# A change to a kernel

A Trainium2 kernel in Tile for eight cores. Each change is traced through the code before it is run; then its result is given, and at the end why.

## The inputs

From the reference program:

~~~python
D_MODEL = 1024
BATCH = 1
SEQ = 256
DEPTH = 2
CHUNK = 64
HEAD_DIM = 64
A_HEADS = 8
A_WIDTH = A_HEADS * HEAD_DIM
A_LEFT_CHUNKS = 8
A_BAND = (A_LEFT_CHUNKS + 1) * CHUNK
REL_CLIP = 256
POOL_WINDOWS = (2, 4, 8, 16)
POOL_GROUPS = 4
POOL_GROUP_DIM = 128
B_WIDTH = POOL_GROUPS * POOL_GROUP_DIM
C_HEADS = 4
C_QK_WIDTH = C_HEADS * 2 * HEAD_DIM
C_V_DIM = 2 * HEAD_DIM
C_WIDTH = C_HEADS * C_V_DIM
Q_BLOCK = 128
ROPE_THETA = 500000.0
ROPE_DIM = HEAD_DIM // 4
N_BRANCH = 3
IN_SIZES = [A_WIDTH] * 3 + [B_WIDTH] + [C_QK_WIDTH] * 2 + [C_WIDTH] + [D_MODEL] * N_BRANCH
D_IN = sum(IN_SIZES)
N_EXPERTS = 64
TOP_K = 8
N_GROUPS = 8
TOPK_GROUPS = 4
EXPERT_DIM = 256
ROUTED_SCALE = 2.5
DISPATCH_BLOCK = 128
DN_ALPHA = (2 * DEPTH) ** 0.25
DN_BETA = (8 * DEPTH) ** -0.25
LN_EPS = 1e-5
RMS_EPS = 1e-5
kernel_name = "hybrid_chunk_causal_moe_trunk"
_drawn_inputs = setup_float32
def setup_float32(seed: int = 0) -> dict:
    key = jax.random.key(0)
    ks = jax.random.split(key, 24)
    L, D, E, F = DEPTH, D_MODEL, N_EXPERTS, EXPERT_DIM
    def nrm(k, shape, scale):
        return jax.random.normal(k, shape, jnp.float32) * scale
    return {
        "x": nrm(ks[0], (BATCH, SEQ, D), 1.0),
        "w_in": nrm(ks[1], (L, D, D_IN), D ** -0.5),
        "rel_bias": nrm(ks[2], (L, A_HEADS, 2 * REL_CLIP + 1), 0.2),
        "pool_w": nrm(ks[3], (L, POOL_GROUPS, POOL_GROUP_DIM, POOL_GROUP_DIM), POOL_GROUP_DIM ** -0.5),
        "pool_scale": 1.0 + nrm(ks[4], (L, B_WIDTH), 0.05),
        "lambda_q1": nrm(ks[5], (L, HEAD_DIM), 0.1),
        "lambda_k1": nrm(ks[6], (L, HEAD_DIM), 0.1),
        "lambda_q2": nrm(ks[7], (L, HEAD_DIM), 0.1),
        "lambda_k2": nrm(ks[8], (L, HEAD_DIM), 0.1),
        "subln_g": 1.0 + nrm(ks[9], (L, C_V_DIM), 0.05),
        "w_branch_a": nrm(ks[10], (L, A_WIDTH, D), A_WIDTH ** -0.5),
        "w_branch_b": nrm(ks[11], (L, B_WIDTH, D), B_WIDTH ** -0.5),
        "w_branch_c": nrm(ks[12], (L, C_WIDTH, D), C_WIDTH ** -0.5),
        "w_out": nrm(ks[13], (L, D, D), D ** -0.5 * DN_BETA),
        "ln1_g": 1.0 + nrm(ks[14], (L, D), 0.05),
        "ln1_b": nrm(ks[15], (L, D), 0.02),
        "router_w": nrm(ks[16], (L, D, E), D ** -0.5),
        "router_bias": nrm(ks[17], (L, E), 0.01),
        "expert_w_gate_up": nrm(ks[18], (L, E, D, 2 * F), D ** -0.5),
        "expert_w_down": nrm(ks[19], (L, E, F, D), F ** -0.5 * DN_BETA),
        "shared_w_gate_up": nrm(ks[20], (L, D, 2 * F), D ** -0.5),
        "shared_w_down": nrm(ks[21], (L, F, D), F ** -0.5 * DN_BETA),
        "ln2_g": 1.0 + nrm(ks[22], (L, D), 0.05),
        "ln2_b": nrm(ks[23], (L, D), 0.02),
    }
def setup_float32(seed=0):
    import zlib
    import numpy as np
    out = dict(_drawn_inputs(seed))
    spreads = {}
    factors = {}
    for name, (base, spread) in spreads.items():
        noise = np.random.default_rng([zlib.crc32(name.encode()), seed]).standard_normal(out[name].shape)
        drawn = base * np.exp(spread * noise) if base else spread * noise
        out[name] = __import__('jax').numpy.asarray(drawn.astype(out[name].dtype))
    for name, factor in factors.items():
        out[name] = (out[name] * factor).astype(out[name].dtype)
    return out
def setup_inputs():
    return {k: jnp.asarray(v).astype(jnp.bfloat16) for k, v in setup_float32(0).items()}
~~~

## The kernel

This version passes the check below. Parts that the changes do not touch are left out, as marked.

~~~python
import numpy as np
import concourse.bass as bass
from concourse import mybir
BF = mybir.dt.bfloat16
F16 = mybir.dt.float16
F32 = mybir.dt.float32
ALU = mybir.AluOpType
ACT = mybir.ActivationFunctionType
AX = mybir.AxisListType
ALL = ("core_a", "core_b", "hbm")
GROUPS = [list(range(8))]
CAP = 4.9
ALPHA = 4 ** 0.25
NEG = -60000.0
def input_shard_spec():
    return {
        "rel_bias": (None, ("core_b", "hbm"), None),
        "pool_w": (None, ("core_a", "core_b"), None, None),
        "pool_scale": (None, ("core_a", "core_b")),
        "w_branch_a": (None, None, ALL),
        "w_branch_b": (None, None, ALL),
        "w_branch_c": (None, None, ALL),
        "expert_w_gate_up": (None, ALL, None, None),
        "expert_w_down": (None, ALL, None, None),
        "shared_w_down": (None, ALL, None),
    }
# ... lines 27 to 73 left out
def kernel(tc, ins, outs):
    import contextlib
    with contextlib.ExitStack() as st:
        st.enter_context(tc.manual_schedule())
        _Kernel(tc, ins, outs, st).run()
class _Kernel:
    def __init__(self, tc, ins, outs, st):
        self.tc, self.ins, self.outs, self.nc = tc, ins, outs, tc.nc
        self.pool = st.enter_context(tc.sbuf_pool(name="sb", bufs=1))
        self.wp = st.enter_context(tc.sbuf_pool(name="wp", bufs=1))
        self.ep = st.enter_context(tc.sbuf_pool(name="ep", bufs=8))
        self.wk = st.enter_context(tc.sbuf_pool(name="wk", bufs=1))
        self.psum = st.enter_context(tc.psum_pool(name="ps", bufs=8))
        self.hist = []
        self.gate = None
        self.turn = 0
    def bank(self, name, dt=F32):
        return self.psum.tile([128, 512 if dt == F32 else 1024], dt, tag="b", name=name)
    def after(self, inst, prev, why):
        self.tc.add_manual_dep(inst, prev.name, mybir.DependencyInfo(mybir.DependencyClass.Sync, mybir.DependencyReason.DATA), reason=why)
# ... lines 94 to 110 left out
    def load_wz(self, l, depth, between=None):
        wz = self.wp.tile([128, 8, 896], BF, name="wz", tag="wz")
# ... lines 113 to 115 left out
        def part(cols):
            for base, off, o in cols:
                self.load(wz[:, :, o:o + 128], src[:, :, bass.ds(off + base, 128)], depth)
# ... lines 119 to 123 left out
    def load_bias(self, l, G, depth):
        for h in range(2):
            rb = self.ins["rel_bias"][l, h]
            for i in range(2):
                self.load(G[:, h, i, :], bass.AP(tensor=rb.tensor, offset=rb.offset + 1 + 128 * i, ap=[[1, 128], [1, 256]]), depth)
    def load_mixer_a(self, l, depth, G=None):
        wp, ins, load = self.wp, self.ins, self.load
        d = {}
        if G is None:
            G = wp.tile([128, 2, 2, 256], BF, name="G", tag="G")
            self.load_bias(l, G, depth)
        d["G"] = G
        pw = d["pw"] = wp.tile([128, 128], BF, name="pw", tag="pw")
        load(pw[:], ins["pool_w"][l, 0], depth)
        psc = d["psc"] = wp.tile([128, 1], BF, name="psc", tag="psc")
        load(psc[:], ins["pool_scale"][l].rearrange("(d o) -> d o", o=1), depth)
        sg = d["sg"] = wp.tile([128, 1], BF, name="sg", tag="sg")
        load(sg[:], ins["subln_g"][l].rearrange("(d o) -> d o", o=1), depth)
        return d
    def load_mixer_b(self, l, d, depth):
        wp, ins, load = self.wp, self.ins, self.load
        wa = d["wa"] = wp.tile([128, 4, 128], BF, name="wa", tag="wa")
        wb = d["wb"] = wp.tile([128, 4, 128], BF, name="wb", tag="wb")
        wc = d["wc"] = wp.tile([128, 4, 128], BF, name="wc", tag="wc")
        load(wa[:], ins["w_branch_a"][l].rearrange("(r p) c -> p r c", p=128), depth)
        load(wb[:], ins["w_branch_b"][l].rearrange("(r p) c -> p r c", p=128), depth)
        def rest():
            load(wc[:], ins["w_branch_c"][l].rearrange("(r p) c -> p r c", p=128), depth)
# ... lines 152 to 154 left out
        if l == 0:
            wo = d["wo"] = self.wk.tile([128, 1024], BF, name="wo0", tag="fd")
            load(wo[:], ins["w_out"][l, bass.ds(self.pid * 128, 128), :], depth)
    def load_wo(self, l, d, depth):
        wo = d["wo"] = self.wp.tile([128, 8, 1024], BF, name="wo", tag="wo")
        s = self.ins["w_out"][l].rearrange("(r p) c -> p r c", p=128)
        for r in range(0, 8, 2):
            self.load(wo[:, r:r + 2, :], s[:, r:r + 2, :], depth)
    def load_router(self, l, d, depth):
        wp, ins, load = self.wp, self.ins, self.load
        rw = d["rw"] = wp.tile([128, 8, 64], BF, name="rw", tag="rw")
        load(rw[:], ins["router_w"][l].rearrange("(k p) c -> p k c", p=128), depth)
        rbb = d["rbb"] = wp.tile([32, 64], BF, name="rbb", tag="rbb")
        load(rbb[:], ins["router_bias"][l].partition_broadcast(32), depth)
    def load_shared(self, l, d, depth):
        wp, ins, load = self.wp, self.ins, self.load
        wsg = d["wsg"] = wp.tile([128, 8, 64], BF, name="wsg", tag="wsg")
        ssrc = ins["shared_w_gate_up"][l].rearrange("(k p) c -> p k c", p=128)
        for u in range(2):
            load(wsg[:, :, 32 * u:32 * u + 32], ssrc[:, :, bass.ds(self.pid * 32 + 256 * u, 32)], depth)
        wsd = d["wsd"] = wp.tile([32, 1024], BF, name="wsd", tag="wsd")
        load(wsd[:], ins["shared_w_down"][l], depth)
    def expert_parts(self, l, experts):
        def parts():
            for p in range(4):
                for e in (2 * p, 2 * p + 1):
                    s = self.ins["expert_w_gate_up"][l, e].rearrange("(k p) c -> p k c", p=128)
                    gu = experts[e][0] = self.ep.tile([128, 8, 512], BF, name="gu", tag="gu")
                    for h in range(2):
                        self.load(gu[:, 4 * h:4 * h + 4, :], s[:, 4 * h:4 * h + 4, :])
                        yield
                for e in (2 * p, 2 * p + 1):
                    experts[e][1] = self.ep.tile([128, 2, 1024], BF, name="dn", tag="dn")
                    self.load(experts[e][1][:], self.ins["expert_w_down"][l, e].rearrange("(k p) c -> p k c", p=128))
                    yield
        it, done = parts(), [0]
        def upto(n):
            while done[0] < min(n, 24):
                next(it)
                done[0] += 1
        return upto
    def layer_norm(self, t32, l, which, outs):
        nc, wk, V, mm = self.nc, self.wk, self.nc.vector, self.nc.tensor.matmul
        mv = self.mv
        jk = wk.tile([128, 256], F16, name="jk2", tag="at")
# ... lines 200 to 206 left out
        var = wk.tile([128, 1], F32, name="var", tag="var")
        V.tensor_scalar(out=var[:], in0=pm[:, 0:1], scalar1=pm[:, 2:3], scalar2=pm[:, 1:2], op0=ALU.mult, op1=ALU.add)
        rstd = wk.tile([128, 1], F32, name="rstd", tag="rstd")
        nc.gpsimd.tensor_tensor(out=rstd[:], in0=var[:], in1=self.mhalf[:], op=ALU.pow)
        u = wk.tile([128, 256], F32, name="u", tag="u")
        V.scalar_tensor_tensor(out=u[:], in0=t32[:], scalar=pm[:, 0:1], in1=self.lnb[:, l, 2 * which, :], op0=ALU.subtract, op1=ALU.mult)
        for o in outs:
            V.scalar_tensor_tensor(out=o[:], in0=u[:], scalar=rstd[:], in1=self.lnb[:, l, 2 * which + 1, :], op0=ALU.mult, op1=ALU.add)
    def warm(self, n):
        b = self.bank("warm")
        for _ in range(n):
            g = self.nc.tensor.matmul(b[:], lhsT=self.zero[:, 0:128], rhs=self.zero[:], start=True, stop=True)
        return g.ins
    def collective(self, outs, sems=1):
        self.turn = 1 - self.turn
        return self.tc.collective(replica_groups=GROUPS, shared_outs=outs, sems=sems, stream=self.turn)
    def run(self):
        nc, tc, ins, pool, wk, bank = self.nc, self.tc, self.ins, self.pool, self.wk, self.bank
        V, S, mm = nc.vector, nc.scalar, nc.tensor.matmul
# ... lines 226 to 234 left out
        self.zero = pool.tile([128, 512], F16, name="zero")
# ... lines 236 to 238 left out
        xin = [wk.tile([128, 1024], BF, name=f"xin{i}", tag="ysl", bufs=2) for i in range(2)]
        identb = pool.tile([128, 128], BF, name="identb")
        tab = pool.tile([128, common.shape[1]], F16, name="tab")
        ptab = pool.tile([128, per.shape[2]], F16, name="ptab")
        xres0 = pool.tile([128, 256], BF, name="xres0")
        lamin = pool.tile([1, 4, 2, 64], BF, name="lamin")
        lnp = wk.tile([4, 2, 4, 256], BF, name="lnp", tag="ysb")
# ... lines 246 to 250 left out
        G0 = self.wp.tile([128, 2, 2, 256], BF, name="G", tag="G")
        wz, more = self.load_wz(0, 0, lambda: self.load_bias(0, G0, 0))
        mix = self.load_mixer_a(0, 0, G0)
# ... lines 254 to 264 left out
        more_experts = self.expert_parts(0, experts)
# ... lines 266 to 275 left out
        cut["ones"] = pool.tile([128, 128], F16, name="ones")[:]
        V.memset(cut["ones"], 1.0)
        flag = pool.tile([128, 4], F32, name="flag")
        identa = pool.tile([128, 128], F16, name="identa")[:]
        one32 = pool.tile([1, 128], F32, name="one32")
        V.memset(one32[:], 1.0)
        mv = self.mv = pool.tile([128, 3], F32, name="mv")
        mhalf = self.mhalf = pool.tile([128, 1], F32, name="mhalf")
        V.memset(mhalf[:], -0.5)
        epsv = self.epsv = pool.tile([128, 3], F32, name="epsv")
        V.memset(epsv[:], 0.0)
        V.memset(epsv[:, 1:2], 256e-5)
        xTc = wk.tile([128, 8, 256], BF, name="xT0", tag="xc")
# ... lines 289 to 297 left out
        lnb = self.lnb = pool.tile([128, 2, 4, 256], BF, name="lnb")
        lamv = pool.tile([128, 2], F32, name="lamv")
        vm = pool.tile([128, 2, 2, 128], F16, name="vm")
        blk32 = self.blk32 = pool.tile([128, 128], F32, name="blk32")
        sel4b = pool.tile([4, 128], BF, name="sel4b")
        LAM0 = [0.8 - 0.6 * float(np.exp(-0.3 * l)) for l in range(2)]
        P = nc.gpsimd
        lp = wk.tile([1, 2, 2, 64], F32, name="lp", tag="th", bufs=2)
        ls = pool.tile([1, 2, 2], F32, name="ls")
        ld = pool.tile([1, 2], F32, name="ld")
        def setup_lambda(step):
            if step == 0:
                V.tensor_tensor(out=lp[:], in0=lamin[:, 0:4:2], in1=lamin[:, 1:4:2], op=ALU.mult)
                V.tensor_reduce(out=ls[:], in_=lp[:], axis=AX.X, op=ALU.add)
                S.activation(ls[:], ls[:], ACT.Exp)
                V.tensor_sub(ld[:], ls[:, 0, :], ls[:, 1, :])
                for l in range(2):
                    P.tensor_copy(vm[:, l, 0, 0:64], cut["ones"][:, 0:64])
                    P.tensor_scalar_mul(vm[:, l, 0, 64:128], cut["ones"][:, 0:64], flag[:, 1:2])
            elif step == 1:
                pl = bank("pl")
                mm(pl[:, 0:2], lhsT=one32[:], rhs=ld[:], start=True, stop=True)
                return lambda: S.copy(lamv[:], pl[:, 0:2])
            else:
                l = step - 2
                P.tensor_scalar(out=lamv[:, l:l + 1], in0=lamv[:, l:l + 1], scalar1=LAM0[l], scalar2=flag[:, 3:4], op0=ALU.add, op1=ALU.mult)
                P.tensor_scalar_add(lamv[:, l:l + 1], lamv[:, l:l + 1], flag[:, 0:1])
                P.tensor_scalar(out=vm[:, l, 1, 0:64], in0=cut["ones"][:, 0:64], scalar1=lamv[:, l:l + 1], scalar2=flag[:, 1:2], op0=ALU.mult, op1=ALU.mult)
                P.tensor_scalar_mul(vm[:, l, 1, 64:128], cut["ones"][:, 0:64], lamv[:, l:l + 1])
        def setup_tables():
            V.tensor_copy(blk32[:], cut["blk"])
            V.tensor_copy(sel4b[:], cut["sel4"][0:4, :])
        def setup_params():
            pbs = []
            for l in range(2):
                for a in range(2):
                    pb = bank("pb")
                    mm(pb[:], lhsT=sel4b[:], rhs=lnp[:, l, 2 * a:2 * a + 2, :], start=True, stop=True)
                    pbs.append((lnb[:, l, 2 * a:2 * a + 2, :].rearrange("p a f -> p (a f)"), pb))
            return lambda: [S.copy(o, pb[:]) for o, pb in pbs]
        V.tensor_copy(flag[:], ptab[:, 768:772])
        V.tensor_scalar_mul(identa, ident, flag[:, 0:1])
        slot_q = lambda c: (c % 2) * 4 + c // 2
        xres = xres0
        xT = None
        for l in range(2):
            if l == 0:
                moving = lambda c: xTc[:, c, :]
                r3 = lambda ap: ap
            else:
                moving = lambda c: xT[:, :, slot_q(c), :]
                r3 = lambda ap: ap.rearrange("p (r t) -> p r t", t=32)
                xTc = wk.tile([128, 8, 256], F16, name="xTc", tag="xc")
                for a in range(2):
                    (V.tensor_copy if a else nc.gpsimd.tensor_copy)(xTc[:].rearrange("p (j a) (r t) -> p a r j t", a=2, r=8)[:, a], xT[:, :, 4 * a:4 * a + 4, :])
            Y = wk.tile([128, 8, 384], F16, name="Y", tag="rx", bufs=2)
            with self.collective([Y[:]]) as cc:
                mt = wk.tile([128, 4096], F16, name="mt", tag="mt")
# ... lines 356 to 360 left out
                msg = wk.tile([128, 384], F16, name="msg", tag="msg")
# ... lines 362 to 364 left out
                if l:
                    more_experts(3)
                kc = wk.tile([128, 256], F16, name="kc", tag="kc")
                S.copy(kc[:], bk[:, 0:256])
                qc = wk.tile([128, 256], F16, name="qc", tag="qc")
                if not l:
                    self.warm(3)
                for k in range(8):
                    mm(r3(bq[:, 0:256]), lhsT=wz[:, k, 0:128], rhs=moving(k), start=k == 0, stop=k == 7)
                    if k == 5:
                        mm(bp_[:, 0:256], lhsT=cut["perm"], rhs=kc[:], start=True, stop=True)
                S.mul(qc[:], bq[:, 0:256], 0.125)
                kr = wk.tile([128, 256], F16, name="kr", tag="kr")
                k1 = wk.tile([128, 256], F16, name="k1", tag="k1")
                qr = wk.tile([128, 256], F16, name="qr", tag="qr")
                q1 = wk.tile([128, 256], F16, name="q1", tag="q1")
                V.tensor_mul(kr[:], kc[:], cos)
                V.tensor_mul(k1[:], bp_[:, 0:256], sin)
                V.tensor_add(kr[:], kr[:], k1[:])
                V.tensor_mul(qr[:], qc[:], cos)
                def perm_q():
                    mm(bp_[:, 256:512], lhsT=cut["perm"], rhs=qc[:], start=True, stop=True)
                def project_values(part=(0, 1), hook=None, hook_at=1):
                    for i in part:
                        bv = bank("bv")
                        for k in range(8):
                            mm(bv[:, 0:256], lhsT=xTc[:, k, 128 * i:128 * i + 128], rhs=wz[:, k, 256:512], start=k == 0, stop=k == 7)
                            if k == hook_at and hook is not None:
                                hook()
                        S.copy(vt[:, i, :], bv[:, 0:256])
                        nc.gpsimd.tensor_tensor(out=vh[:, i], in0=vt[:, i, 0:128].unsqueeze(1).to_broadcast([128, 2, 128]), in1=vm[:, l], op=ALU.mult)
                def score():
                    V.tensor_mul(q1[:], bp_[:, 256:512], sin)
                    V.tensor_add(qr[:], qr[:], q1[:])
                    G = mix["G"]
                    sc_ = [bank(f"s{h}") for h in range(2)]
                    for h in range(2):
                        for i in (1, 0):
                            n = 128 * (i + 1)
                            dst = sc_[h][:, 128 * i:128 * i + n]
                            mm(dst, lhsT=qr[64 * h:64 * h + 64, 128 * i:128 * i + 128], rhs=kr[64 * h:64 * h + 64, 0:n], start=True, stop=False)
                            lo = 256 - n
                            mm(dst, lhsT=identa, rhs=G[:, h, i, lo:256][:, ::-1], start=False, stop=False)
                            mm(sc_[h][:, 128 * i + n - 64:128 * i + n], lhsT=cut["mrow"][0:1, 0:128], rhs=cut["mrow"][0:1, 128:192], start=False, stop=True)
                    return sc_
                nmx = wk.tile([128, 2, 2], F32, name="nmx", tag="nmx")
                sm = wk.tile([128, 2, 2], F32, name="sm", tag="sm")
                rs = wk.tile([128, 2, 2], F32, name="rs", tag="rs")
                def softmax(sc_):
                    for h in range(2):
                        for i in (1, 0):
                            n = 128 * (i + 1)
                            src = sc_[h][:, 128 * i:128 * i + n]
                            V.tensor_reduce(out=nmx[:, h, i:i + 1], in_=src, axis=AX.X, op=ALU.max, negate=True)
                            S.activation(pA[:, h, 128 * i:128 * i + n], src, ACT.Exp, bias=nmx[:, h, i:i + 1], accum_out=sm[:, h, i:i + 1])
                    for h in range(2):
                        V.reciprocal(rs[:, h], sm[:, h])
                        for i in (1, 0):
                            n = 128 * (i + 1)
                            V.tensor_scalar_mul(pA[:, h, 128 * i:128 * i + n], pA[:, h, 128 * i:128 * i + n], rs[:, h, i:i + 1])
                def pool_mix():
                    pmx = bank("pmx")
                    for i in range(2):
                        mm(pmx[:, 0:128], lhsT=vt[:, i, 128:256], rhs=mg[:, 128 * i:128 * i + 128], start=i == 0, stop=i == 1)
                    mx = wk.tile([128, 128], F16, name="mx", tag="mx")
                    S.copy(mx[:], pmx[:, 0:128])
                    return mx
                if l:
                    project_values((0,), perm_q)
                    box = []
                    def attend():
                        box.append(score())
                        softmax(box[0])
                    project_values((1,), attend, 3)
                else:
                    self.warm(2)
                    perm_q()
                    self.warm(4)
                    sc_ = score()
                    setup_lambda(0)
                    lam_copy = setup_lambda(1)
                    self.warm(2)
                    softmax(sc_)
                    lam_copy()
                    setup_lambda(2)
                    project_values()
                last_gate = [None]
                def gates(b):
                    bg = bank("bg")
                    for k in range(8):
                        last_gate[0] = mm(r3(bg[:, 0:256]), lhsT=wz[:, k, 512 + 128 * b:640 + 128 * b], rhs=moving(k), start=k == 0, stop=k == 7)
                    return lambda: S.activation(gt[:, b, :], bg[:, 0:256], ACT.Tanh, scale=0.5)
                late = [gates(0)] if l else []
                mx = pool_mix()
                for h in range(2):
                    pt = bank("ptP", F16)
                    for n in range(3):
                        nc.tensor.transpose(pt[:, n * 128:n * 128 + 128], pA[:, h, n * 128:n * 128 + 128], ident)
                    (V.tensor_copy if h else S.copy)(pT[:, h], pt[:, 0:384])
                oC = bank("oC")
                V.memset(oC[:].rearrange("p (i d) -> p i d", i=2)[:, :, 128:129], (128 * 1e-5) ** 0.5)
# ... lines 466 to 470 left out
                pyb = bank("pyb")
                mm(pyb[:, 0:128], lhsT=mix["pw"][:], rhs=mx[:], start=True, stop=True)
                jk = wk.tile([128, 129], F16, name="jk", tag="jk")
                ms = wk.tile([128, 2], F32, name="ms", tag="ms")
# ... lines 475 to 477 left out
                sg32 = wk.tile([128, 1], F32, name="sg32", tag="sg32")
                V.tensor_scalar(out=sg32[:], in0=mix["sg"][:], scalar1=1.0 - LAM0[l], scalar2=flag[:, 1:2], op0=ALU.mult, op1=ALU.mult)
                V.tensor_scalar_add(sg32[:], sg32[:], flag[:, 0:1])
                psc32 = wk.tile([128, 1], F32, name="psc32", tag="psc32")
                V.tensor_copy(psc32[:], mix["psc"][:])
                V.tensor_scalar_mul(msg[:, 256:384], pyb[:, 0:128], psc32[:])
                on = wk.tile([128, 2, 128], F16, name="on", tag="on")
                S.mul(on[:, 0, :], oC[:, 0:128], ms[:, 0:1])
                V.tensor_scalar_mul(on[:, 1, :], oC[:, 256:384], ms[:, 1:2])
                self.warm(5)
                poT = bank("poT", F16)
                for i in range(2):
# ... lines 490 to 492 left out
                for b in range(l, 3):
                    late.append(gates(b))
                    if b == l:
                        self.gate = last_gate[0].ins
                        more_experts(5 if l else 4)
                for f in late:
                    f()
# ... lines 500 to 502 left out
                xa = wk.tile([128, 256], F32, name="xa", tag="xa")
                V.tensor_scalar_mul(xa[:], xres[:], ALPHA)
                if l:
                    self.warm(2)
                cc.wait_inc(cc.sems[0], inc, acquire=[Y[:]])
            part_out = l == 0
            if part_out:
                hr = wk.tile([128, 8, 256], F16, name="hr", tag="rx", bufs=2)
            else:
                hr = wk.tile([128, 8, 32], F16, name="M", tag="M", bufs=1)
            with self.collective([hr[:]]) as cc:
                bA, bB, bC = bank("bA"), bank("bB"), bank("bC")
                for r in range(4):
                    mm(bA[:, 0:256], lhsT=mix["wa"][:, r, :], rhs=Y[:, r, 0:256], start=r == 0, stop=r == 3)
                for r in range(4):
                    mm(bB[:, 0:256].rearrange("p (a t) -> p a t", a=2), lhsT=mix["wb"][:, r, :], rhs=Y[:, 2 * r:2 * r + 2, 256:384], start=r == 0, stop=r == 3)
                for r in range(4):
                    mm(bC[:, 0:256], lhsT=mix["wc"][:, r, :], rhs=Y[:, 4 + r, 0:256], start=r == 0, stop=r == 3)
                for b, bk in enumerate((bA, bB, bC)):
                    V.scalar_tensor_tensor(out=ma[:, b, :], in0=gt[:, b, :], scalar=1.0, in1=bk[:, 0:256], op0=ALU.add, op1=ALU.mult)
                    if b == 1:
                        V.tensor_add(ma[:, 0, :], ma[:, 0, :], ma[:, 1, :])
                if part_out:
                    finish_params = setup_params()
                else:
                    self.warm(7)
                mg_ = wk.tile([128, 256], F16, name="mgd", tag="mgd")
                gm_ = V.tensor_add(mg_[:], ma[:, 0, :], ma[:, 2, :])
                if part_out:
                    hsb = wk.tile([128, 2, 1024], F16, name="hsb", tag="ysb")
                    tot = 0
                    for i in range(2):
                        for n in range(2):
                            bo = bank("bo")
                            mm(bo[:], lhsT=mg_[:, i::2], rhs=mix["wo"][:, 512 * n:512 * n + 512], start=True, stop=True)
                            (S.copy if n else V.tensor_copy)(hsb[:, i, 512 * n:512 * n + 512], bo[:])
                        tot += cc.remote_dma_broadcast_einops(hr[64 * i:64 * i + 64], hsb[:, i, :], remote_sem=cc.sems[0],
                                                              rearrange="R (S t) (j f) -> S (j t) R f", sizes=dict(t=16, j=4))
                    finish_params()
                    g = self.warm(5)
                else:
                    tot = cc.remote_dma_broadcast_einops(hr[:], mg_[:], remote_sem=cc.sems[0], rearrange="R p (S t) -> S p R t")
                    g = gm_.ins
                self.gate = g
                more_experts(8 if l else 7)
                cc.wait_inc(cc.sems[0], tot, acquire=[hr[:]])
            x1t = wk.tile([128, 2, 1024], F16, name="x1t", tag="rx", bufs=2)
            wtok = wk.tile([128, 2, 8], F16, name="wtok", tag="wtok")
            with self.collective([x1t[:], wtok[:]], sems=2) as cc:
                bh = bank("bh")
                for r in range(8):
                    if part_out:
                        mm(bh[:, 0:256], lhsT=cut["q2"], rhs=hr[:, r, :], start=r == 0, stop=r == 7)
                    else:
                        for j in range(4):
                            mm(bh[32 * j:32 * j + 32, 0:256], lhsT=hr[:, r, :], rhs=mix["wo"][:, r, 256 * j:256 * j + 256], start=r == 0, stop=r == 7, tile_position=(0, 32 * j))
                t1 = wk.tile([128, 256], F32, name="t1", tag="t")
                V.scalar_tensor_tensor(out=t1[:], in0=bh[:, 0:256], scalar=0.5, in1=xa[:], op0=ALU.mult, op1=ALU.add, accum_out=mv[:, 0:1])
                x1 = wk.tile([128, 256], F32, name="x1", tag="x1")
                x1h = wk.tile([128, 256], F16, name="x1h", tag="x16")
# ... lines 563 to 566 left out
                rbh = wk.tile([32, 64], F32, name="rbh", tag="rbh")
                nc.gpsimd.tensor_scalar_add(rbh[:], mix["rbb"][:], 0.5)
                x1l = wk.tile([128, 256], F16, name="x1l", tag="x1l")
                gx = V.tensor_sub(x1l[:], x1[:], x1h[:])
                ptx = bank("ptx", F16)
                x32 = wk.tile([128, 2, 256], F16, name="x32", tag="x32")
                blg = bank("blg")
                for n, part in enumerate((x1h, x1l)):
                    for a in range(2):
                        nc.tensor.transpose(ptx[:, 256 * n + a * 128:256 * n + (a + 1) * 128], part[:, a * 128:(a + 1) * 128], ident)
                    (V.tensor_copy if n else S.copy)(x32[:, n, :], ptx[:, 256 * n:256 * n + 256])
                    for c in range(8):
                        s = slot_q(c)
                        mm(blg[0:32, 0:64], lhsT=x32[:, n, 32 * s:32 * s + 32], rhs=mix["rw"][:, c, :], start=n + c == 0, stop=n + c == 8)
                self.gate = gx.ins
                more_experts(10)
                rth = wk.tile([32, 64], F32, name="rth", tag="rth")
                S.activation(rth[:], blg[0:32, 0:64], ACT.Tanh, scale=0.5)
                ch = wk.tile([32, 64], F32, name="ch", tag="ch")
                V.scalar_tensor_tensor(out=ch[:], in0=rth[:], scalar=0.5, in1=rbh[:], op0=ALU.mult, op1=ALU.add)
                sc = wk.tile([32, 64], F32, name="sc", tag="sc")
                nc.gpsimd.tensor_scalar(out=sc[:], in0=rth[:], scalar1=0.5, scalar2=0.5, op0=ALU.mult, op1=ALU.add)
                g8 = wk.tile([32, 8, 8], F32, name="g8", tag="g8")
                for g in range(8):
                    V.max(out=g8[:, g, :], in_=ch[:, 8 * g:8 * g + 8])
                gs = wk.tile([32, 8], F32, name="gs", tag="gs")
                V.tensor_add(gs[:], g8[:, :, 0], g8[:, :, 1])
                gm = wk.tile([32, 8], F32, name="gm", tag="gm")
                V.max(out=gm[:], in_=gs[:])
                pen = wk.tile([32, 8], F32, name="pen", tag="pen")
                V.tensor_scalar(out=pen[:], in0=gs[:], scalar1=gm[:, 3:4], scalar2=1.0, op0=ALU.is_ge, op1=ALU.subtract)
                mk = wk.tile([32, 64], F32, name="mk", tag="mk")
                V.scalar_tensor_tensor(out=mk[:].rearrange("p (g e) -> p g e", g=8), in0=pen[:].unsqueeze(2).to_broadcast([32, 8, 8]), scalar=1e30,
                                       in1=ch[:].rearrange("p (g e) -> p g e", g=8), op0=ALU.mult, op1=ALU.add)
                t8 = wk.tile([32, 8], F32, name="t8", tag="t8")
                g = V.max(out=t8[:], in_=mk[:])
                ws = wk.tile([32, 64], F32, name="ws", tag="ws")
                wsum = wk.tile([32, 1], F32, name="wsum", tag="wsum")
                V.scalar_tensor_tensor(out=ws[:], in0=mk[:], scalar=t8[:, 7:8], in1=sc[:], op0=ALU.is_ge, op1=ALU.mult, accum_out=wsum[:])
                V.reciprocal(wsum[:], wsum[:])
                self.gate = g.ins
                more_experts(99)
                w16 = wk.tile([32, 64], F16, name="w16", tag="w16")
                V.tensor_scalar(out=w16[:], in0=ws[:], scalar1=wsum[:], scalar2=1.25, op0=ALU.mult, op1=ALU.mult)
                self.warm(1)
                totw = 0
                for i in range(2):
# ... lines 614 to 616 left out
            yr = wk.tile([128, 8, 256], F16, name="yr", tag="rx", bufs=2)
            with self.collective([yr[:]]) as cc:
                xTs = wk.tile([128, 8, 2, 128], F16, name="xTs", tag="xc")
                for h in range(2):
# ... lines 621 to 624 left out
                    S.copy(xTs[:, 4 * h:4 * h + 4].rearrange("p c i t -> p (c i t)"), pt[:])
                self.warm(3)
                mov1 = lambda c: xTs[:, c].rearrange("p i t -> p (i t)")
                bs = bank("bs")
                for c in range(8):
                    mm(bs[0:64, 0:256], lhsT=mix["wsg"][:, c, :], rhs=mov1(c), start=c == 0, stop=c == 7)
                ths = wk.tile([32, 256], F32, name="ths", tag="u")
                S.activation(ths[:], bs[0:32, 0:256], ACT.Tanh, scale=0.5)
                us = wk.tile([32, 256], F32, name="us", tag="xa")
                S.mul(us[:], bs[32:64, 0:256], 0.5)
                hs = wk.tile([32, 2, 128], F16, name="hs", tag="hs")
                self.warm(4)
                msk = wk.tile([128, 2, 8], F16, name="msk", tag="msk")
                g = V.tensor_single_scalar(out=msk[:], in_=wtok[:], scalar=0.0, op=ALU.is_gt)
                w32 = wk.tile([128, 2, 8], F32, name="w32", tag="w32")
                nc.gpsimd.tensor_copy(w32[:], wtok[:])
                bp = bank("bp")
                mm(bp[:, 0:8], lhsT=cut["tri"], rhs=msk[:, 0, :], start=True, stop=True)
                mm(bp[:, 8:16], lhsT=cut["tri"], rhs=msk[:, 1, :], start=True, stop=False)
                mm(bp[:, 8:16], lhsT=cut["ones"], rhs=msk[:, 0, :], start=False, stop=True)
                mm(bp[:, 16:24], lhsT=cut["ones"], rhs=msk[:, 0, :], start=True, stop=False)
                mm(bp[:, 16:24], lhsT=cut["ones"], rhs=msk[:, 1, :], start=False, stop=True)
                yb = [bank(f"yb{n}") for n in range(4)]
                posm = wk.tile([128, 2, 8], F32, name="posm", tag="posm")
                V.scalar_tensor_tensor(out=posm[:], in0=bp[:, 0:16].rearrange("p (i e) -> p i e", i=2), scalar=1.0, in1=msk[:], op0=ALU.add, op1=ALU.mult)
                sels, selws, xgs, ups, ysls = {}, {}, {}, {}, {}
                mo = wk.tile([128, 4096], F16, name="mo", tag="mt")
                def sel_stage(p):
                    sel = mo[:, 2048 + 256 * p:2304 + 256 * p].rearrange("p (i s) -> p i s", i=2)
                    for i in range(2):
                        for q in range(2):
                            e = 2 * p + q
                            V.tensor_scalar(out=sel[:, i, 64 * q:64 * q + 64], in0=cut["iota"], scalar1=posm[:, i, e:e + 1], scalar2=None, op0=ALU.is_equal)
                    sels[p] = sel
                def selw_stage(p):
                    sel = mo[:, 3072 + 256 * p:3328 + 256 * p].rearrange("p (i s) -> p i s", i=2)
                    for i in range(2):
                        for q in range(2):
                            e = 2 * p + q
                            nc.gpsimd.tensor_scalar(out=sel[:, i, 64 * q:64 * q + 64], in0=sels[p][:, i, 64 * q:64 * q + 64], scalar1=w32[:, i, e:e + 1], scalar2=None, op0=ALU.mult)
                    selws[p] = sel
                def gather_stage(p):
                    xg = mo[:, 1024 * (p % 2):1024 * (p % 2) + 1024].rearrange("p (c s) -> p c s", c=8)
                    for h in range(2):
                        bx = bank("bx")
                        for c in range(4):
                            for i in range(2):
                                mm(bx[:, 128 * c:128 * c + 128], lhsT=x1t[:, i, (4 * h + c) * 128:(4 * h + c + 1) * 128], rhs=sels[p][:, i, :], start=i == 0, stop=i == 1)
                        (V.tensor_copy if h else S.copy)(xg[:, 4 * h:4 * h + 4, :].rearrange("p c s -> p (c s)"), bx[:])
                    xgs[p] = xg
                def up_stage(p):
                    bh_ = bank("bgu")
                    for q in range(2):
                        gu = experts[2 * p + q][0]
                        for f in range(4):
                            o = 256 * (f // 2) + 128 * q + 64 * (f % 2)
                            for c in range(8):
                                mm(bh_[:, o:o + 64], lhsT=gu[:, c, 128 * f:128 * f + 128], rhs=xgs[p][:, c, 64 * q:64 * q + 64], start=c == 0, stop=c == 7)
                    th = wk.tile([128, 256], F32, name="th", tag="th", bufs=2)
                    S.activation(th[:], bh_[:, 0:256], ACT.Tanh, scale=0.5)
                    V.scalar_tensor_tensor(out=th[:], in0=th[:], scalar=1.0, in1=bh_[:, 0:256], op0=ALU.add, op1=ALU.mult)
                    ht = wk.tile([128, 2, 2, 64], F16, name="ht", tag="ht", bufs=2)
                    V.tensor_mul(ht[:].rearrange("p q f s -> p (q f s)"), th[:], bh_[:, 256:512])
                    ups[p] = ht
                def down_stage(p):
                    ht = ups[p]
                    ysl = wk.tile([128, 1024], F16, name="ysl", tag="ysl", bufs=2)
                    ysls[p] = ysl
                    bys = []
                    def drain(n):
                        if p == 3:
                            V.tensor_copy(ysl[:, 512 * n:512 * n + 256], bys[n][:, 0:256])
                            S.copy(ysl[:, 512 * n + 256:512 * n + 512], bys[n][:, 256:512])
                        else:
                            (S.copy if n else V.tensor_copy)(ysl[:, 512 * n:512 * n + 512], bys[n][:])
                    for n in range(2):
                        by = bank("by")
                        bys.append(by)
                        for f in range(2):
                            for q in range(2):
                                mm(by[64 * q:64 * q + 64, :], lhsT=ht[:, q, f, :], rhs=experts[2 * p + q][1][:, f, 512 * n:512 * n + 512], start=f == 0, stop=f == 1, tile_position=(0, 64 * q))
                        if n == 0 or p < 3:
                            drain(n)
                    return lambda: drain(1)
                def scatter_stage(p):
                    for i in range(2):
                        for n in range(2):
                            mm(yb[2 * i + n][:], lhsT=swt[:, p, i, :], rhs=ysls[p][:, 512 * n:512 * n + 512], start=False, stop=p == 3)
                for p in range(3):
                    sel_stage(p)
                gather_stage(0)
                V.scalar_tensor_tensor(out=ths[:], in0=ths[:], scalar=1.0, in1=bs[0:32, 0:256], op0=ALU.add, op1=ALU.mult)
                V.tensor_mul(hs[:].rearrange("p i t -> p (i t)"), ths[:], us[:])
                sel_stage(3)
                gather_stage(1)
                mxc = wk.tile([128, 1], F32, name="mxc", tag="mxc")
                V.tensor_reduce(out=mxc[:], in_=bp[:, 16:24], axis=AX.X, op=ALU.max)
                mxi = wk.tile([128, 1], mybir.dt.int32, name="mxi", tag="mxi")
                V.tensor_copy(mxi[:], mxc[:])
                up_stage(0)
                for p in range(4):
                    selw_stage(p)
                swt = wk.tile([128, 4, 2, 128], F16, name="swt", tag="swt")
                gather_stage(2)
                if l == 0:
                    wz, more = self.load_wz(1, CAP)
                    mix_n = self.load_mixer_a(1, CAP)
                nmax = nc.values_load(mxi[0:1, 0:1], min_val=0, max_val=256)
                up_stage(1)
                down_stage(0)
                for i in range(2):
                    for n in range(2):
                        mm(yb[2 * i + n][:], lhsT=hs[:, i, :], rhs=mix["wsd"][:, 512 * n:512 * n + 512], start=True, stop=False)
                bsw = bank("bsw", F16)
                for k in range(4):
                    for i in range(2):
                        nc.tensor.transpose(bsw[:, (2 * k + i) * 128:(2 * k + i + 1) * 128], selws[k][:, i, :], ident)
                S.copy(swt[:].rearrange("p a i t -> p (a i t)"), bsw[:])
                gather_stage(3)
                up_stage(2)
                down_stage(1)
                scatter_stage(0)
                down_stage(2)
                up_stage(3)
                scatter_stage(1)
                scatter_stage(2)
                drain3 = down_stage(3)
                with tc.If(nmax > 64):
                    wov = wk.tile([128, 2, 8], F16, name="wov", tag="wov")
                    V.scalar_tensor_tensor(out=wov[:], in0=posm[:], scalar=64.5, in1=w32[:], op0=ALU.is_ge, op1=ALU.mult)
                    with tc.For_i(0, 8) as e:
                        we = wk.tile([128, 2, 1], F16, name="we", tag="we")
                        V.tensor_copy(we[:], wov[:, :, bass.ds(e, 1)])
                        bw = bank("bw")
                        for i in range(2):
                            mm(bw[:, 128 * i:128 * i + 128], lhsT=we[:, i, :].to_broadcast([128, 128]), rhs=ident, start=True, stop=True)
                        wb = wk.tile([128, 256], F16, name="wb", tag="wb")
                        S.copy(wb[:], bw[:, 0:256])
                        for f in range(2):
                            fg = wk.tile([128, 2, 8, 128], BF, name="fg", tag="ysb")
                            fd = wk.tile([128, 1024], BF, name="fd", tag="fd")
                            for u in range(2):
                                nc.gpsimd.dma_start(out=fg[:, u], in_=ins["expert_w_gate_up"][l, bass.ds(e, 1)].rearrange("o (k p) c -> p (o k) c", p=128)[:, :, 256 * u + 128 * f:256 * u + 128 * f + 128])
                            nc.gpsimd.dma_start(out=fd[:], in_=ins["expert_w_down"][l, bass.ds(e, 1), 128 * f:128 * f + 128, :].rearrange("o p c -> (o p) c"))
                            bf = bank("bf")
                            for u in range(2):
                                for c in range(8):
                                    mm(bf[:, 256 * u:256 * u + 256], lhsT=fg[:, u, c, :], rhs=mov1(c), start=c == 0, stop=c == 7)
                            fth = wk.tile([128, 256], F32, name="fth", tag="th", bufs=2)
                            S.activation(fth[:], bf[:, 0:256], ACT.Tanh, scale=0.5)
                            V.scalar_tensor_tensor(out=fth[:], in0=fth[:], scalar=1.0, in1=bf[:, 0:256], op0=ALU.add, op1=ALU.mult)
                            V.tensor_mul(fth[:], fth[:], bf[:, 256:512])
                            fh = wk.tile([128, 256], F16, name="fh", tag="ht", bufs=2)
                            V.tensor_mul(fh[:], fth[:], wb[:])
                            for i in range(2):
                                for n in range(2):
                                    mm(yb[2 * i + n][:], lhsT=fh[:, 128 * i:128 * i + 128], rhs=fd[:, 512 * n:512 * n + 512], start=False, stop=False)
                drain3()
                scatter_stage(3)
                ysb = wk.tile([128, 2, 1024], F16, name="ysb", tag="ysb", bufs=1)
                tot = 0
                for i in range(2):
                    for n in range(2):
                        (S.copy if n else V.tensor_copy)(ysb[:, i, 512 * n:512 * n + 512], yb[2 * i + n][:])
                    tot += cc.remote_dma_broadcast_einops(yr[64 * i:64 * i + 64], ysb[:, i, :], remote_sem=cc.sems[0],
                                                          rearrange="R (S t) (j f) -> S (j t) R f", sizes=dict(t=16, j=4))
                V.tensor_scalar_mul(x1[:], x1[:], ALPHA)
                g = self.warm(5)
                self.warm(6 if l else 7)
                if l == 0:
                    self.gate = g
# ... lines 796 to 800 left out
            if last:
                rx = wk.tile([128, 2, 1024], BF, name="xlast", tag="rx", bufs=2)
            else:
                rx = wk.tile([128, 8, 256], F16, name="xT", tag="rx", bufs=2)
            with self.collective([rx[:]], sems=1 + last) as cc:
# ... lines 806 to 808 left out
                t2 = wk.tile([128, 256], F32, name="t2", tag="t")
                V.scalar_tensor_tensor(out=t2[:], in0=bt[:, 0:256], scalar=1.0, in1=x1[:], op0=ALU.mult, op1=ALU.add, accum_out=mv[:, 0:1])
                if not last:
                    x2 = wk.tile([128, 256], F32, name="x2", tag="x2")
                    x2h = wk.tile([128, 256], F16, name="x2h", tag="x16")
# ... lines 814 to 817 left out
                    xm = wk.tile([128, 256], F16, name="xm", tag="x32")
                    g = S.copy(xm[:], pt[:, 0:256])
                    self.warm(6)
                    inc = cc.remote_dma_broadcast_einops(rx[:], xm[:], remote_sem=cc.sems[0], repeat="R p f -> S p R f")
                    cc.wait_inc(cc.sems[0], inc, acquire=[rx[:]])
                    more_experts = self.expert_parts(1, experts_n)
                    self.gate = g.ins
                    rest()
# ... lines 826 to 828 left out
                    xT = rx[:].rearrange("p r (c t) -> p r c t", c=8)
                    xres, mix, experts = x2, mix_n, experts_n
                else:
                    xo = wk.tile([128, 256], BF, name="xo", tag="x16")
# ... lines 833 to 839 left out
~~~

## The check

Each version is built for the chip and then run in the instruction-level simulator with its race detector on. The run must end, and the outputs must be finite and agree with the reference within bounds. A version can fail by a data race, a semaphore race, a deadlock, NaN or inf, wrong values, a read of memory that it has not written, or a refusal by the build. The simulator fills memory that was never written with NaN and refuses most reads of bytes that still belong to an earlier tile. Tile gives a tile its slot at its first write; tiles of one tag take their slots in the order in which the code first writes them, while other ready work may be reordered; a deadlock over slots is found when the kernel is built.

## Change 1, to the kernel above

~~~diff
--- before.py
+++ after.py
@@ -443,7 +443,7 @@
                     sc_ = score()
                     setup_lambda(0)
                     lam_copy = setup_lambda(1)
-                    self.warm(2)
+                    self.warm(5)
                     softmax(sc_)
                     lam_copy()
                     setup_lambda(2)
@@ -579,7 +579,7 @@
                         s = slot_q(c)
                         mm(blg[0:32, 0:64], lhsT=x32[:, n, 32 * s:32 * s + 32], rhs=mix["rw"][:, c, :], start=n + c == 0, stop=n + c == 8)
                 self.gate = gx.ins
-                more_experts(10)
+                more_experts(10 if l else 9)
                 rth = wk.tile([32, 64], F32, name="rth", tag="rth")
                 S.activation(rth[:], blg[0:32, 0:64], ACT.Tanh, scale=0.5)
                 ch = wk.tile([32, 64], F32, name="ch", tag="ch")
@@ -633,7 +633,13 @@
                 us = wk.tile([32, 256], F32, name="us", tag="xa")
                 S.mul(us[:], bs[32:64, 0:256], 0.5)
                 hs = wk.tile([32, 2, 128], F16, name="hs", tag="hs")
+                V.scalar_tensor_tensor(out=ths[:], in0=ths[:], scalar=1.0, in1=bs[0:32, 0:256], op0=ALU.add, op1=ALU.mult)
+                V.tensor_mul(hs[:].rearrange("p i t -> p (i t)"), ths[:], us[:])
                 self.warm(4)
+                yb = [bank(f"yb{n}") for n in range(4)]
+                for i in range(2):
+                    for n in range(2):
+                        mm(yb[2 * i + n][:], lhsT=hs[:, i, :], rhs=mix["wsd"][:, 512 * n:512 * n + 512], start=True, stop=False)
                 msk = wk.tile([128, 2, 8], F16, name="msk", tag="msk")
                 g = V.tensor_single_scalar(out=msk[:], in_=wtok[:], scalar=0.0, op=ALU.is_gt)
                 w32 = wk.tile([128, 2, 8], F32, name="w32", tag="w32")
@@ -644,7 +650,6 @@
                 mm(bp[:, 8:16], lhsT=cut["ones"], rhs=msk[:, 0, :], start=False, stop=True)
                 mm(bp[:, 16:24], lhsT=cut["ones"], rhs=msk[:, 0, :], start=True, stop=False)
                 mm(bp[:, 16:24], lhsT=cut["ones"], rhs=msk[:, 1, :], start=False, stop=True)
-                yb = [bank(f"yb{n}") for n in range(4)]
                 posm = wk.tile([128, 2, 8], F32, name="posm", tag="posm")
                 V.scalar_tensor_tensor(out=posm[:], in0=bp[:, 0:16].rearrange("p (i e) -> p i e", i=2), scalar=1.0, in1=msk[:], op0=ALU.add, op1=ALU.mult)
                 sels, selws, xgs, ups, ysls = {}, {}, {}, {}, {}
@@ -703,18 +708,14 @@
                         for f in range(2):
                             for q in range(2):
                                 mm(by[64 * q:64 * q + 64, :], lhsT=ht[:, q, f, :], rhs=experts[2 * p + q][1][:, f, 512 * n:512 * n + 512], start=f == 0, stop=f == 1, tile_position=(0, 64 * q))
-                        if n == 0 or p < 3:
-                            drain(n)
-                    return lambda: drain(1)
-                def scatter_stage(p):
-                    for i in range(2):
+                        drain(n)
+                def scatter_stage(p, tok=(0, 1)):
+                    for i in tok:
                         for n in range(2):
                             mm(yb[2 * i + n][:], lhsT=swt[:, p, i, :], rhs=ysls[p][:, 512 * n:512 * n + 512], start=False, stop=p == 3)
                 for p in range(3):
                     sel_stage(p)
                 gather_stage(0)
-                V.scalar_tensor_tensor(out=ths[:], in0=ths[:], scalar=1.0, in1=bs[0:32, 0:256], op0=ALU.add, op1=ALU.mult)
-                V.tensor_mul(hs[:].rearrange("p i t -> p (i t)"), ths[:], us[:])
                 sel_stage(3)
                 gather_stage(1)
                 mxc = wk.tile([128, 1], F32, name="mxc", tag="mxc")
@@ -732,9 +733,6 @@
                 nmax = nc.values_load(mxi[0:1, 0:1], min_val=0, max_val=256)
                 up_stage(1)
                 down_stage(0)
-                for i in range(2):
-                    for n in range(2):
-                        mm(yb[2 * i + n][:], lhsT=hs[:, i, :], rhs=mix["wsd"][:, 512 * n:512 * n + 512], start=True, stop=False)
                 bsw = bank("bsw", F16)
                 for k in range(4):
                     for i in range(2):
@@ -744,11 +742,6 @@
                 up_stage(2)
                 down_stage(1)
                 scatter_stage(0)
-                down_stage(2)
-                up_stage(3)
-                scatter_stage(1)
-                scatter_stage(2)
-                drain3 = down_stage(3)
                 with tc.If(nmax > 64):
                     wov = wk.tile([128, 2, 8], F16, name="wov", tag="wov")
                     V.scalar_tensor_tensor(out=wov[:], in0=posm[:], scalar=64.5, in1=w32[:], op0=ALU.is_ge, op1=ALU.mult)
@@ -779,7 +772,12 @@
                             for i in range(2):
                                 for n in range(2):
                                     mm(yb[2 * i + n][:], lhsT=fh[:, 128 * i:128 * i + 128], rhs=fd[:, 512 * n:512 * n + 512], start=False, stop=False)
-                drain3()
+                down_stage(2)
+                up_stage(3)
+                scatter_stage(1)
+                scatter_stage(2, (0,))
+                down_stage(3)
+                scatter_stage(2, (1,))
                 scatter_stage(3)
                 ysb = wk.tile([128, 2, 1024], F16, name="ysb", tag="ysb", bufs=1)
                 tot = 0
~~~

### Trace

**1. The hunks, in order.**
- Layer 0 only: `self.warm(2)` becomes `self.warm(5)` before `softmax(sc_)`. Three more matmuls, in one warm bank (tag "b").
- `more_experts(10)` becomes 9 at l=0. One load in `ep` moves to a later call.
- The two V instructions that form `hs` move up to just after `hs` is made. They touch `ths` (tag "u"), `us` (tag "xa") and bank `bs`.
- `yb` (four tag-"b" banks) and its four start=True matmuls move up before `bp`. They read `mix["wsd"]`.
- `down_stage` drains both halves inline and returns nothing. `scatter_stage` gains `tok`.
- The `tc.If(nmax > 64)` block now comes after `scatter_stage(0)`. `down_stage(2)`, `up_stage(3)`, `scatter_stage(1)`, `scatter_stage(2)` and `down_stage(3)` follow it, with `scatter_stage(2)` split by token half. `drain3` is gone.

**2. Warm-up.** `b = self.bank("warm")` is taken once per call, so the number of tiles is unchanged. Each matmul has `start=True, stop=True` on that bank, and nothing reads it. The operand `self.zero` is read as before. Three further writes from TensorE to one bank follow its queue order; the Trainium skill's PSUM page states that matmuls start and complete in program order. Closed.

**3. Expert loads.** `parts()` yields six times per p: four `gu` halves and two `dn`. Load 10 is the second half of the gu for e=3. It was requested at gate `gx` and is now requested at `more_experts(99)`, whose gate is `V.max(out=t8...)`. `upto` runs `while done[0] < min(n, 24)`, so all 24 are still issued. The first reader of that tile, `up_stage(1)`, is written later. `load` is left out, so its own queue waits are not visible; its gate is an earlier V instruction that needs none of these weights. No cycle appears.

**4. Are the inputs of the moved `hs` ready?** `ths` is written by `S.activation(ths[:], bs[0:32...])` and `us` by `S.mul(us[:], bs[32:64...], 0.5)`, both just above the new place. The STT has one PSUM input, `bs[0:32, 0:256]`, and one SBUF input. `hs` is [32,2,128], written whole through the rearranged view, before the matmuls read it. ScalarE and VectorE both read `bs`, and Tile orders accesses by two engines to one bank. `wsd` is loaded in `load_shared`, which also loads `wsg`. `wsg` is already read by the `bs` matmuls, so the call precedes this place in both layers.

**5. Do `yb`'s bits survive?** Each `yb` tile is [128,512] F32, exactly 2 KiB and one bank. The first matmul writes M=128 × N=512 with start=True, so every column is begun. Later writes are `scatter_stage` and the overflow matmuls, all start=False. The new order is scatter 0, overflow, scatter 1, scatter 2 in halves, scatter 3. `stop=p == 3` stays on the final write to each bank. The sum has the same terms as before, each once: `tok=(0,)` covers yb[0] and yb[1], `tok=(1,)` covers yb[2] and yb[3].

**6. Do eight banks suffice with `yb` held from the start?** Before `yb`, `bs` has had its last reader, and the warm bank ends on TensorE. Four banks remain.
- `bp` takes one until `mxc`. `gather_stage(0)` and `gather_stage(1)` each use two `bx`, copied out at once. Peak: 4 + 1 + 2, with one spare.
- After `mxc`, `bgu` takes one, then `bx` two, `bgu` one, `by` two, `bsw` one. Each has its last reader written before its successors demand more than four.
- In the If, `bw` and `bf` take one each.
- After it, `by` ×2, `bgu`, `by` ×2, each drained inline.

Could the slots be handed out in a strict ring, so that a ninth tile waits for `yb`? The old code wrote `yb` after `down_stage(0)` and then wrote `bsw`, two `bx`, `bgu`, two `by` and more before `yb` ended. That exceeds eight, and that version was built, so a free slot is taken rather than a fixed next one.

**7. Tags of two slots across the If.** `ht` is the new case. Tiles: up 0, up 1, up 2, then `fh` in the loop, then up 3. `down_stage(0)` frees up 0's slot for up 2, and `down_stage(1)` frees up 1's. Up 2's `ht` now stays live across the If, since `down_stage(2)` comes after. Would the second `fh` (f=1) of an iteration hang? The f=0 `fh` takes the free slot; its last readers are that trip's four `yb` matmuls. The f=1 `fh` can take the same slot when they finish. It does not need up 2's slot, given the free-pool behaviour in step 6. Up 3 then takes a slot freed by `fh` or by `down_stage(2)`. If the If is skipped, up 1's former slot is simply free.

`th`: the `th` of up 0, up 1 and up 2 each have their last reader, `V.tensor_mul(ht...)`, before the If, so both slots are free for `fth`.

**8. `ysl`, two slots.** Down 0 takes one and down 1 the other. `scatter_stage(0)` is written before `down_stage(2)`, freeing the first. `scatter_stage(1)` is written before `down_stage(3)`, freeing the second. `scatter_stage(2, (1,))` after `down_stage(3)` reads `ysls[2]`, whose slot is distinct from `ysls[3]`. Nothing in the If uses the tag.

**9. Other tiles that cross the If.** `xgs[3]` lies in `mo` at columns 1024 to 2047; `up_stage(3)` reads it after the block. The block writes `wov`, `we`, `wb`, `fg` (tag "ysb"), `fd`, `fth` and `fh`, none under tag "mt". `swt` and the expert weights are untouched too. `ysb` is first written after the last `fg`. The block reads `posm`, `w32` and `xTs`, all written earlier. `nmax` is loaded before `up_stage(1)`, so the condition exists. No `drain3` reference remains.

**10. Split drain at p=3.** V writes columns 0–255 and S writes 256–511 of each half, now for n=1 inline too. Together they cover the 1024 columns that `scatter_stage(3)` reads. Two readers of one `by` bank are ordered by Tile.

**11. Weighing.** No fault has been met. The riskiest new access is the loop's `fh` while up 2's `ht` holds one of two slots; the free slot from `down_stage(1)` and the `yb` matmuls that end each `fh` close it. The residual risk is how the builder treats that live slot inside the loop, and the unseen `load`. The forecast is a pass.

Verdict before the run: it passes the check (chance of passing: 88 in 100).

### Result

The version deadlocked.

~~~text
concourse.bass_interp.DeadlockException: Deadlock detected!
Tile fh_1176 (needed by I-1128, BassTileConditionalBlock from kernel.py::745) is waiting for a slot of tag 'ht' of pool 'wk' (bufs=2); only 1 of that tag's slots is held (by ht_1109), but this control-flow block can't start until as many are free as its body uses.
If the tiles on a line above must be live at the same time, raise bufs= for their tag or give some of them another tag.
Core 0, ins I-1216, InstMatmult from kernel.py::710 deadlocked waiting for instruction I-1188, InstMatmult from kernel.py::765 to start in instruction I-1216
Core 0, ins I-1216, InstMatmult from kernel.py::710 deadlocked waiting for instruction I-1128, BassTileConditionalBlock from kernel.py::745 to start in instruction I-1216
Core 0, ins I-1217, InstMatmult from kernel.py::710 deadlocked waiting for instruction I-1216, InstMatmult from kernel.py::710 to start in instruction I-1217
Core 0, ins I-1217, InstMatmult from kernel.py::710 deadlocked waiting for instruction I-1188, InstMatmult from kernel.py::765 to start in instruction I-1217
Core 0, ins I-1218, InstMatmult from kernel.py::710 deadlocked waiting for instruction I-1216, InstMatmult from kernel.py::710 to start in instruction I-1218
Core 0, ins I-1219, InstMatmult from kernel.py::710 deadlocked waiting for instruction I-1217, InstMatmult from /op
~~~

## Trying a fix

The message says that the block at line 745, `tc.If(nmax > 64)`, cannot start because ht_1109 holds one of the two slots of tag `ht`. Its loop body writes two `fh` tiles of that tag, one per `f`, so both slots must be free. Three `ht` tiles are written before the block. `down_stage(0)` and `down_stage(1)` release the first two; the third, from `up_stage(2)`, is read only by `down_stage(2)`, which the change moved behind the block. Those matmuls, I-1216 and I-1217 at line 710, wait for the block: a cycle. Step 7 wrongly let one free slot serve both `fh` tiles. The message's last line is cut. The last reader of `ht` must precede the block. Moving only `down_stage(2)` does that without more SBUF, and `up_stage(3)` stays behind. The block's `th` slots are already released.

~~~diff
--- before.py
+++ after.py
@@ -743,4 +743,5 @@
                 down_stage(1)
                 scatter_stage(0)
+                down_stage(2)
                 with tc.If(nmax > 64):
                     wov = wk.tile([128, 2, 8], F16, name="wov", tag="wov")
@@ -773,5 +774,4 @@
                                 for n in range(2):
                                     mm(yb[2 * i + n][:], lhsT=fh[:, 128 * i:128 * i + 128], rhs=fd[:, 512 * n:512 * n + 512], start=False, stop=False)
-                down_stage(2)
                 up_stage(3)
                 scatter_stage(1)
~~~

Both `ht` slots are released before the block. `down_stage(2)` takes the `ysl` slot that `scatter_stage(0)` released; no tile in the block uses that tag. Its two `by` banks are drained inline, so only the four `yb` banks cross the block, leaving four for one `bw` and two `bf`; the passing kernel left three. The sums keep their terms. The remaining risk is a second fault hidden by the deadlock, among the early `yb` matmuls or the left-out lines, which looks small. Chance of passing: 91 in 100.

The patched version passed the check.

The pass confirms that the block can start once `down_stage(2)` stands before it. This cures the fault for the check; the patched version was not run on a chip. It gives up the part of the change that put `down_stage(2)` after the block; the rest stays. "The last reader of `ht` must precede the block" is too strong: the message also offers more `bufs=` or another tag.

## Why change 1 failed

With two `fh` tiles in the body and `bufs=2`, any `ht` tile still to be read after the block is one too many.

In the passing kernel `down_stage(2)`, `up_stage(3)` and `down_stage(3)` all stood before the If. No `ht` was live across it, and the deferred `drain3` reads banks, not `ht`.

On a chip. The build stops while the instructions are being ordered, so no program exists and nothing reaches a chip.

The trace in hindsight. Step 7 found the place and closed it wrongly: "The f=1 `fh` can take the same slot when they finish. It does not need up 2's slot, given the free-pool behaviour in step 6." Step 6's inference about bank order says nothing of a conditional block, which is scheduled as one unit. The same up-front count clears `th`, because both of its slots are free there.

Step 6 also miscounted: "`bw` and `bf` take one each" omits the second `f` trip. The body makes one `bw` and two `bf`, three banks; beside the four `yb` they still fit in eight. Step 11 named the right access as riskiest but cited the same false closing argument.

To carry over. When work is moved from before a Tile `If` or loop to after it, list the tiles that become live across the block and, for each tag the body shares with them, require that there are enough slots, free or already held by the body's tiles, for all the body's tiles of that tag (up to `bufs`) before the block starts.
